# A change to a kernel

A Trainium2 kernel in raw Bass. Each change is traced through the code before it is run; then its result is given, and at the end why.

## The inputs

From the reference program:

~~~python
D_MODEL = 2048
BATCH = 1
SEQ = 256
DEPTH = 2
HEAD_DIM = 128
A_WIDTH = D_MODEL // 2
A_GROUPS = A_WIDTH // 128
CHUNK = 128
B_HEADS = (D_MODEL // 2) // HEAD_DIM
B_WIDTH = B_HEADS * HEAD_DIM
DILATED_PAIRS = ((128, 1), (512, 4), (2048, 16))
ATT_BLOCK = 128
C_HEADS = D_MODEL // HEAD_DIM
C_WIDTH = C_HEADS * HEAD_DIM
D_FF = 4 * D_MODEL
N_EVEN = (DEPTH + 1) // 2
N_ODD = DEPTH // 2
RMS_EPS = 1e-6
LN_EPS = 1e-5
kernel_name = "hybrid_gmlp_dilated_stickbreak_trunk"
_drawn_inputs = setup_inputs
def setup_inputs(seed: int = 0) -> dict:
    key = jax.random.key(seed)
    ks = jax.random.split(key, 16)
    f32 = jnp.float32
    def nrm(k, shape, scale):
        return jax.random.normal(k, shape, f32) * scale
    def gain(k, shape):
        return 1.0 + 0.02 * jax.random.normal(k, shape, f32)
    return {
        "x": jax.random.normal(ks[0], (BATCH, SEQ, D_MODEL), f32),
        "norm_pre_mix": gain(ks[1], (DEPTH, D_MODEL)),
        "norm_post_mix": gain(ks[2], (DEPTH, D_MODEL)),
        "norm_pre_ffn": gain(ks[3], (DEPTH, D_MODEL)),
        "norm_post_ffn": gain(ks[4], (DEPTH, D_MODEL)),
        "ab_w_in": nrm(ks[5], (N_EVEN, D_MODEL, 2 * A_WIDTH + 3 * B_WIDTH), D_MODEL ** -0.5),
        "sgu_ln_g": gain(ks[6], (N_EVEN, A_WIDTH)),
        "sgu_ln_b": nrm(ks[7], (N_EVEN, A_WIDTH), 0.02),
        "sgu_w": nrm(ks[8], (N_EVEN, A_GROUPS, CHUNK, CHUNK), CHUNK ** -0.5),
        "sgu_b": 1.0 + nrm(ks[9], (N_EVEN, A_GROUPS, CHUNK), 0.1),
        "ab_w_out": nrm(ks[10], (N_EVEN, A_WIDTH + B_WIDTH, D_MODEL), (A_WIDTH + B_WIDTH) ** -0.5),
        "sb_w_in": nrm(ks[11], (N_ODD, D_MODEL, 3 * C_WIDTH), D_MODEL ** -0.5),
        "sb_w_out": nrm(ks[12], (N_ODD, C_WIDTH, D_MODEL), C_WIDTH ** -0.5),
        "ffn_w1": nrm(ks[13], (DEPTH, D_MODEL, D_FF), D_MODEL ** -0.5),
        "ffn_w2": nrm(ks[14], (DEPTH, D_FF, D_MODEL), D_FF ** -0.5),
    }
def setup_inputs(seed=0):
    import zlib
    import numpy as np
    out = dict(_drawn_inputs(seed))
    spreads = {}
    factors = {'norm_post_mix': 2.941,
     'norm_pre_ffn': 3.245,
     'norm_post_ffn': 10.363,
     'sgu_ln_g': 6.931,
     'sgu_ln_b': 7.124}
    for name, (base, spread) in spreads.items():
        noise = np.random.default_rng([zlib.crc32(name.encode()), seed]).standard_normal(out[name].shape)
        drawn = base * np.exp(spread * noise) if base else spread * noise
        out[name] = __import__('jax').numpy.asarray(drawn.astype(out[name].dtype))
    for name, factor in factors.items():
        out[name] = (out[name] * factor).astype(out[name].dtype)
    return out
~~~

## The kernel

This version passes the check below. Parts that the changes do not touch are left out, as marked.

~~~python
from contextlib import ExitStack
import numpy as np
import concourse.bass as bass
from concourse import mybir
F32 = mybir.dt.float32
F32R = mybir.dt.float32r
ALU = mybir.AluOpType
ACT = mybir.ActivationFunctionType
AX = mybir.AxisListType
P = 128
T = 256
TB = T // P
D = 2048
KT = D // P
NC = 512
TICKS = KT // 2
QUARTERS = 4
RING = 4
# ... lines 19 to 27 left out
HG = 4
# ... lines 29 to 33 left out
TRI = 3 * P
FAR = 1e30
ROW_HALVES = [(b, slice(h * D // 2, (h + 1) * D // 2)) for b in range(TB) for h in range(2)]
X_PARTS = 4
STORES_SP = ((0, 0, 4, 2), (0, 4, 8, 4), (1, 0, 4, 6), (1, 4, 6, 7), (1, 7, 8, 9))
STORE_ACT = (1, 6, 7, 8)
U_IN0, U_OUT0, U_FFN0, U_IN1, U_OUT1, U_FFN1, UNITS = 0, 10, 14, 46, 58, 62, 94
OUT_ORDER = ([(u, s) for u in range(3) for s in range(6)] + [(u, s) for u in range(3) for s in (6, 7)]
             + [(3, s) for s in range(8)])
OUT_BUF = [0, 1, 2, 0]
OUT_POST = {20: 0, 22: 1, 24: 2}
GATE, GATE_HI, GATE_LO = (5, 7, 10, 12), (6, 9, 11, 13), (6, 9, 11, 13)
# ... lines 46 to 51 stand in the diff
    p = np.arange(P)[:, None]
    j = np.arange(P)[None, :]
    dist = np.concatenate([p - j, p + P - j, p - j], axis=1)
    causal = dist >= 0
    count = (causal & (dist <= 128)).astype(np.float32) + (causal & (dist % 4 == 0)) + (causal & (dist % 16 == 0))
    far = np.where(count > 0, dist, FAR)
    strict = p < j
    keep = np.concatenate([strict, np.ones((P, P), bool), strict], axis=1)
    mask = np.where(keep, 0.0, -FAR)
    suffix = np.where(p >= j, -1.0, 0.0)
    return np.concatenate([suffix, -np.ones((P, P)), far, count, mask], axis=1).astype(np.float32)
def trunk_kernel(nc, x_in, pre_mix, post_mix, pre_ffn, post_ffn, ab_w_in, ln_g, ln_b, sgu_w, sgu_b,
                 ab_w_out, sb_w_in, sb_w_out, ffn_w1, ffn_w2, shapes, out):
    ctx = ExitStack()
    with ctx:
        def sb(name, shape, dt=F32):
            return ctx.enter_context(nc.sbuf_tensor(name, shape, dt))
        def sem(name):
            return ctx.enter_context(nc.semaphore(name))
        x_sb = sb("x_sb", [P, TB, D])
        y_sb = sb("y_sb", [P, TB, D])
# ... lines 73 to 79 left out
        cst = sb("cst", [P, 3 * TRI + 3 * P])
        gpre = sb("gpre", [P, 4 * KT])
        qT = sb("qT", [P, HG, T])
        kT = sb("kT", [P, HG, T])
        v_sb = sb("v_sb", [P, TB, NC])
        soft_hi = sb("soft_hi", [P, 2, TRI], F32R)
        soft_lo = sb("soft_lo", [P, 2, TRI], F32R)
        sum_mats = sb("sum_mats", [P, 2 * P], F32R)
        zs = sb("zs", [P, HG, TRI])
        tmp = sb("tmp", [P, HG, TRI])
        ssy = sb("ssy", [P, TB, 4])
        ssx = sb("ssx", [P, TB, 2])
        rst = sb("rst", [P, 10])
# ... lines 93 to 95 left out
        bn = sb("bn", [P, TB, 2, 6])
        bna = sb("bna", [P, TB, 2])
        mx = sb("mx", [P, 2, HG])
        den = sb("den", [P, 2, HG])
        rden = sb("rden", [P, 2, HG])
        ps = ctx.enter_context(nc.psum_tensor("ps", [P, 8, 512], F32))
        ident = cst[:, 0:P]
        far_c, count_c, mask_c = (cst[:, 3 * P + i * TRI:3 * P + (i + 1) * TRI] for i in range(3))
        act_hi, act_lo = act_pair[:, :, 0, :], act_pair[:, :, 1, :]
        va_n = y_sb[:, 0, :].rearrange("p (b c) -> p b c", b=TB)
        uT = y_sb[:, 1, :].rearrange("p (f t) -> p f t", t=T)
        sgu_nat = v_sb[:, :, :].rearrange("p b (g j) -> p (b g) j", j=P)
        sgu_bb = v_sb[:, :, :].rearrange("p b (g j) -> p (b g) j", j=P)
        sgu_wT = zs[:, :, :].rearrange("p h c -> p (h c)")[:, 0:GROUPS * P].rearrange("p (g i) -> p g i", i=P)
        gain_rows = tmp[0:4 * KT, HG - 1, 0:P]
        q_flat, k_flat = (t[:, :, :].rearrange("p h t -> p (h t)").rearrange("p (b n) -> p b n", b=TB)
                          for t in (qT, kT))
        relu_tok, sq_tok, sq_T = q_flat, k_flat, qT
        q_tok, k_tok = k_flat, y_sb[:, 0, 0:T * HG].rearrange("p (b n) -> p b n", b=TB)
        junk = tmp[:, 0:HG, :].rearrange("p h c -> p (h c)")
        junk_x = zs[:, 0:HG, :].rearrange("p h c -> p (h c)")
# ... lines 117 to 142 left out
        post_done = sem("post_done")
# ... lines 144 to 163 left out
        s_elo0 = sem("s_elo0")
        s_ehi = sem("s_ehi")
        s_elo = sem("s_elo")
        s_y0 = sem("s_y0")
        f_relu, f_sq, f_turned, f_hi, f_half = (sem(n) for n in ("f_relu", "f_sq", "f_turned", "f_hi", "f_half"))
        s_ln = sem("s_ln")
        s_mix, s_sgt, s_gate, s_ghi, s_glo = (sem(n) for n in ("s_mix", "s_sgt", "s_gate", "s_ghi", "s_glo"))
        s_turned = sem("s_turned")
        s_sc = sem("s_sc")
        s_zs = sem("s_zs")
# ... lines 174 to 181 stand in the diff
        s_sp = sem("s_sp")
        s_sums = sem("s_sums")
        s_sphi = sem("s_sphi")
        s_splo = sem("s_splo")
        s_S = sem("s_S")
        s_e = sem("s_e")
        s_a = sem("s_a")
        s_o = sem("s_o")
        s_ohi = sem("s_ohi")
        s_olo = sem("s_olo")
        def store(engine, b, first, end, done):
            engine.wait_ge(s_xupd, 2 * X_PARTS * 3 + done)
            cols = slice(first * D // (2 * X_PARTS), end * D // (2 * X_PARTS))
# ... lines 195 to 197 left out
        def _(sp):
# ... lines 199 to 215 left out
            def load_gain(gain, layer, free_after):
                sp.wait_ge(post_done, free_after)
# ... lines 218 to 259 left out
            sp.dma_start(v_sb[:, :, :].rearrange("p b n -> p (b n)"),
# ... lines 261 to 277 left out
        def _(pool):
            nc.gpsimd.memset(rs_bc[:, :], 0.0).then_inc(s_warm, 1)
            nc.gpsimd.memset(neg_half[:, :], -0.5).then_inc(s_half, 1)
            nc.gpsimd.memset(ident, 0.0).then_inc(s_zero, 1)
            pool.wait_ge(s_zero, 1)
            nc.gpsimd.affine_select(out=ident, in_=ident, compare_op=ALU.not_equal, fill=1.0, base=0,
# ... lines 284 to 286 left out
            def power(cols):
# ... lines 288 to 290 left out
                nc.gpsimd.tensor_tensor(rst[:, cols], rst[:, cols], neg_half[:, 0:cols.stop - cols.start], ALU.pow
# ... lines 292 to 306 left out
        def _(act):
            def conv(u, t):
# ... lines 309 to 315 left out
                nc.scalar.activation(w_hi[:, t % RING, :, :], w_raw[:, t // 2, h:h + 2, :], ACT.Copy
# ... lines 317 to 322 left out
            def unit(u, post, extras=None, first=1):
                for t in range(first, TICKS):
                    for f in (extras or {}).get(t, []):
                        f()
                    conv_at(u, t)
                post()
                for f in (extras or {}).get(TICKS, []):
                    f()
                if not (isinstance(u, int) and u == UNITS - 1):
                    conv(u + 1, 4)
            def unit_finished(u):
                act.wait_ge(pe_ticks, 8 * u + 8)
            def nothing():
                pass
            def split_pair(k, j, part):
                for i in range(2):
                    kt = 2 * j + i
                    last = nc.scalar.activation(act_hi[:, kt, part], ps[:, x_bank(k, j), i * T + part.start:i * T + part.stop],
                                                ACT.Copy, scale=gpre[:, k * KT + kt:k * KT + kt + 1])
# ... lines 342 to 359 left out
            def first_fill():
                def first_kt(kt, landed, done):
                    act.wait_ge(landed, 16)
                    nc.scalar.activation(w_hi[:, kt // 2, kt % 2, :], w_raw[:, 0, kt, :], ACT.Copy).then_inc(done, 1)
# ... lines 364 to 401 left out
                if k < 4:
                    conv(u, 0)
                    conv(u, 1)
                    split_block0(k, 0)
                ready(1)
                square_y(source[1], 3, 1)
                if k < 4:
                    conv(u, 2)
                    split_block0(k, 1)
                    fill(k, u)
# ... lines 412 to 429 stand in the diff
                act.wait_ge(s_zs, 4 * grp + (L0_HEADS + 2 * b + 2))
                nc.scalar.activation(t, z, ACT.Abs).then_inc(s_ab, 1)
                act.wait_ge(s_ab, 3 * pair + 1)
                nc.scalar.activation(t, t, ACT.Exp, scale=-1.0).then_inc(s_ab, 1)
                act.wait_ge(s_ab, 3 * pair + 2)
                nc.scalar.activation(t, t, ACT.Ln, bias=1.0).then_inc(s_ab, 1)
            def l1_soft_hi(b, grp):
                act.wait_ge(s_sp, 2 * grp + (b + 1))
                if b == 1:
                    act.wait_ge(s_S, 2 * grp + 1)
                nc.scalar.activation(soft_hi[:, :, :], tmp[:, 2 * b:2 * b + 2, :], ACT.Copy).then_inc(s_sphi, 1)
            def l1_weights(b, grp):
                z = zs[:, 2 * b:2 * b + 2, :]
                act.wait_ge(s_e, 2 * grp + (b + 1))
                nc.scalar.activation(z, z, ACT.Exp).then_inc(s_a, 1)
            def l1_extras(grp):
                return {1: [lambda: l1_logs(0, grp)], 3: [lambda: l1_logs(1, grp)], 4: [lambda: l1_soft_hi(0, grp)],
# ... lines 447 to 455 stand in the diff
                        act.wait_ge(s_yg, 6 * (u0 == U_OUT1) + 2 * c + 1)
                    square_y(ps[:, 2 * OUT_BUF[c] + b, :], c, b)
            def out_phase(u0, extras, k):
                for t in range(1, 28):
                    for f in extras.get(t, []):
                        f()
                    if t in OUT_POST:
                        act.wait_ge(pe_ticks, 8 * u0 + t)
                        sum_squares_psum(u0, OUT_POST[t])
                    conv_at(u0 + t // 8, t % 8)
# ... lines 466 to 470 left out
                transition(k, u0 + 4, [ps[:, b, :] for b in range(TB)], ready)
            def ffn(u0, layer):
                f0 = 16 * layer
                def squares_of(g, j):
                    u, f = u0 + 8 * g + j, f0 + 4 * g + j
                    unit_finished(u)
                    act.wait_ge(post_done, u)
                    if isinstance(g, int) and g == 0 and j == 0:
                        act.wait_ge(s_pow, POWERS_TO_X[2 * layer + 1])
                    for b in range(TB):
                        last = nc.scalar.activation(relu_tok[:, b, :], ps[:, 2 * (j % 2) + b, :], ACT.Relu,
                                                    scale=rst[:, 6 + b:7 + b])
# ... lines 483 to 485 left out
                def split_hi(g, j):
                    act.wait_ge(f_turned, f0 + 4 * g + (j + 1))
                    for i in range(0, 4, 2):
                        nc.scalar.activation(hid_hi[:, 4 * j + i:4 * j + i + 2, :], sq_T[:, i:i + 2, :], ACT.Copy
                                             ).then_inc(f_hi, 1)
                def group_up(g):
                    for j in range(4):
                        unit(u0 + 8 * g + j, lambda: squares_of(g, j), {3: [lambda: split_hi(g, j - 1)]} if j else None)
                def group_down(g):
                    unit(u0 + 8 * g + 4, nothing, {3: [lambda: split_hi(g, 3)]})
                    with act.Fori(1, 4) as j:
                        unit(u0 + 8 * g + 4 + j, nothing)
# ... lines 498 to 503 left out
                total = [junk[:, b * NC:(b + 1) * NC] for b in range(TB)]
# ... lines 505 to 510 left out
                for j in range(3):
                    def post(j=j):
                        for b in range(TB):
                            act.wait_ge(s_ysum, 6 * layer + 2 * j + b + 1)
                            square_y(total[b], j, b)
                    unit(u + j, post, {3: [lambda: split_hi(FGROUPS - 1, 3)]} if j == 0 else None)
                for t in range(1, 4):
                    conv_at(u + 3, t)
                transition(2 * layer + 2, u + 4, [ps[:, HELD + b, :] for b in range(TB)], ready)
            def load_gain_rows(i, g, l, signal):
                act.dma_start(tmp[i * KT:(i + 1) * KT, HG - 1, 0:P], g[l].rearrange("(k p) -> k p", p=P)
# ... lines 522 to 526 left out
            nc.scalar.activation(gpre[:, 0:KT], ps[:, 0, 0:KT], ACT.Copy).then_inc(s_prep, 1)
# ... lines 528 to 530 left out
            def gelu_v(j):
                unit_finished(j)
                act.wait_ge(s_pow, 1)
                for b in range(TB):
                    last = nc.scalar.activation(va_n[:, b, j * NC:(j + 1) * NC], ps[:, 2 * j + b, :], ACT.Gelu,
                                                scale=rst[:, 6 + b:7 + b])
                last.then_inc(act_post, 1)
            def gelu_u(j):
                unit_finished(2 + j)
                for b in range(TB):
                    last = nc.scalar.activation((q_flat, k_flat)[j][:, b, :], ps[:, 2 * j + b, :], ACT.Gelu,
                                                scale=rst[:, 6 + b:7 + b])
                last.then_inc(act_post, 1)
            def gate_hi(m):
                act.wait_ge(s_gate, m + 1)
                nc.scalar.activation(hid_hi[:, 2 * m:2 * m + 2, :],
                                     gated[m % 2], ACT.Copy).then_inc(s_ghi, 1)
            def small_parts():
                act.wait_ge(s_prepT, 2)
                nc.scalar.activation(gpre[:, KT:4 * KT], ps[:, 5, KT:4 * KT], ACT.Copy).then_inc(s_prep, 1)
            unit(0, lambda: gelu_v(0), first=4)
            unit(1, lambda: gelu_v(1), {6: [small_parts]})
# ... lines 553 to 559 stand in the diff
                act.wait_ge(s_cst, 16)
                nc.scalar.activation(sum_mats[:, :], cst[:, P:3 * P], ACT.Copy).then_inc(s_sums, 1)
            qkv_group(U_IN1, {9: [suffix_matrices]})
            for g in range(1, L1_GROUPS):
                qkv_group(U_IN1 + 3 * g, l1_extras(g - 1))
            out_phase(U_OUT1, l1_extras(L1_GROUPS - 1), 3)
            ffn(U_FFN1, 1)
            store(act, *STORE_ACT)
        @block.vector
        def _(dve):
            steps, powers = [0], [0]
            def chain(ins):
                steps[0] += 1
                ins.then_inc(s_dve, 1)
                dve.wait_ge(s_dve, steps[0])
# ... lines 575 to 584 left out
            def unit(u, post, extras=None, first=1):
                for t in range(first, TICKS):
                    for f in (extras or {}).get(t, []):
                        f()
                    conv_at(u, t)
                post()
                for f in (extras or {}).get(TICKS, []):
                    f()
                if not (isinstance(u, int) and u == UNITS - 1):
                    conv(u + 1, 4)
            def unit_finished(u):
                dve.wait_ge(pe_ticks, 8 * u + 8)
            def rsqrt(dst, src, scale, eps):
                nc.vector.tensor_scalar(dst, src, scale, eps, ALU.mult, ALU.add).then_inc(s_mean, 1)
# ... lines 599 to 609 left out
            def update_cols(b, cols):
                nc.vector.scalar_tensor_tensor(x_sb[:, b, cols], y_sb[:, b, cols], rst[:, 2 + b:3 + b],
# ... lines 612 to 649 left out
            def mean_x(k):
                dve.wait_ge(s_ssx, 4 * (k + 1))
                chain(nc.vector.tensor_reduce(rst[:, 4:6], ssx[:, :, :], AX.X, ALU.add))
                return raise_power(nc.vector.tensor_scalar(rst[:, 6:8], rst[:, 4:6], 1.0 / D, RMS_EPS,
                                                           ALU.mult, ALU.add))
            def turn(dst, src, squares):
                for n in squares:
                    tp, fq = n // 4, n % 4
                    rows = src[32 * tp:32 * tp + 32, :, :].rearrange("p b (h q f) -> p b h q f", h=4, q=4)
                    cols = dst[32 * fq:32 * fq + 32, :, :].rearrange("p h (b q t) -> p b h q t", b=TB, q=4)
                    last = nc.vector.transpose(cols[:, :, :, tp, :], rows[:, :, :, fq, :])
                return last
            def turns(plan, dst, src):
                at, extras = 0, {}
                for t, n in plan.items():
                    extras[t] = [lambda a=at, n=n: turn(dst, src, range(a, a + n))]
                    at += n
                return extras
            def merged(*plans):
                every = {}
                for plan in plans:
                    for t, f in plan.items():
                        every[t] = every.get(t, []) + f
                return every
            def transition(k, u, take):
                dve.wait_ge(s_ssy, 8 * (k - 1) + 6)
                chain(nc.vector.tensor_reduce(rst[:, 0:2], ssy[:, :, 0:3], AX.X, ALU.add))
                chain(nc.vector.tensor_scalar(rst[:, 0:2], rst[:, 0:2], 1.0 / D, RMS_EPS, ALU.mult, ALU.add))
                def mean_y(b):
                    dve.wait_ge(s_ssy, 8 * (k - 1) + 7 + b)
                    return raise_power(nc.vector.tensor_scalar(rst[:, 2 + b:3 + b], ssy[:, b, 3:4], 1.0 / D,
                                                               rst[:, b:b + 1], ALU.mult, ALU.add))
# ... lines 682 to 696 left out
                dve.sem_inc(post_done, 1)
# ... lines 698 to 707 left out
            def l0_scores(h, head):
                dve.wait_ge(s_sc, head + 1)
                dve.wait_ge(s_cst, 16)
                nc.vector.scalar_tensor_tensor(zs[:, h, :], far_c, -(2.0 ** -(head + 1)), ps[:, 4 + h, 0:TRI],
                                               ALU.mult, ALU.add).then_inc(s_zs, 1)
            def halves(t):
                return t[:, :, 0:P], t[:, :, P:TRI]
            def l0_max(grp):
                dve.wait_ge(s_zs, 4 * grp + 4)
                for i, z in enumerate(halves(zs)):
                    nc.vector.tensor_reduce(mx[:, i, :], z, AX.X, ALU.max).then_inc(s_sm, 1)
            def l0_less_max(grp):
                dve.wait_ge(s_sm, 4 * grp + 2)
                for i, z in enumerate(halves(zs)):
                    m = mx[:, i, :].unsqueeze(2).broadcast_to([P, HG, z.shape[2]])
                    nc.vector.tensor_tensor(z, z, m, ALU.subtract).then_inc(s_sm, 1)
            def l0_count(grp):
                dve.wait_ge(s_ex, grp + 1)
                chain(nc.vector.tensor_tensor(zs[:, :, :], zs[:, :, :],
                                              count_c.unsqueeze(1).broadcast_to([P, HG, TRI]), ALU.mult))
            def l0_normalise(grp):
                for i, z in enumerate(halves(zs)):
                    chain(nc.vector.tensor_reduce(den[:, i, :], z, AX.X, ALU.add))
                chain(nc.vector.reciprocal(rden[:, :, :], den[:, :, :]))
# ... lines 732 to 746 stand in the diff
                nc.vector.tensor_tensor(hid_lo[:, bass.ds(tile, 2), :], ps[:, 6 + b, :].rearrange("p (h t) -> p h t", t=T),
                                        hid_hi[:, bass.ds(tile, 2), :].bitcast(F32), ALU.subtract).then_inc(s_olo, 1)
# ... lines 749 to 756 stand in the diff
            def l1_softplus(b, grp):
                dve.wait_ge(s_ab, 6 * grp + 3 * b + 3)
                t = tmp[:, 2 * b:2 * b + 2, :]
                nc.vector.scalar_tensor_tensor(t, zs[:, 2 * b:2 * b + 2, :], 0.0, t, ALU.max, ALU.add).then_inc(s_sp, 1)
            def l1_exponent(b, grp):
                dve.wait_ge(s_S, 2 * grp + (b + 1))
                for z, sums in ((zs[:, 2 * b:2 * b + 2, 0:T], ps[:, 6, :]), (zs[:, 2 * b:2 * b + 2, T:TRI], ps[:, 7, 0:T])):
                    last = nc.vector.tensor_tensor(z, z, sums.rearrange("p (h t) -> p h t", h=2), ALU.add)
                last.then_inc(s_e, 1)
            def l1_soft_lo(b, grp):
                dve.wait_ge(s_sphi, 2 * grp + (b + 1))
                nc.vector.tensor_tensor(soft_lo[:, :, :], tmp[:, 2 * b:2 * b + 2, :], soft_hi[:, :, :].bitcast(F32), ALU.subtract
                                        ).then_inc(s_splo, 1)
            def l1_extras(grp):
                return {3: [lambda: l1_softplus(0, grp)], 6: [lambda: l1_softplus(1, grp), lambda: l1_soft_lo(0, grp)],
# ... lines 772 to 779 stand in the diff
                                                       ALU.mult, *(() if factor is None else (ALU.mult,)))
                    last.then_inc(post_done, 1)
                    if i < 2:
                        dve.wait_ge(post_done, u + (i + 1))
                k_turns = turns(TURNS_K, kT, k_tok)
                k_turns[20] = [lambda: turn(kT, k_tok, range(12, 16)).then_inc(s_turned, 1)]
                extras = merged(extras, turns(q_plan, qT, q_tok), k_turns,
                                {24: [lambda h=h: scores(h) for h in range(HG)]})
                for i, post in enumerate((lambda: scaled(0, q_tok, SCALE), lambda: scaled(1, k_tok),
                                          lambda: scaled(2, v_sb))):
                    unit(u + i, post, {t - 8 * i: f for t, f in extras.items() if 8 * i < t <= 8 * i + 8})
            def out_phase(u0, extras, k):
                def post(c, t):
                    dve.wait_ge(pe_ticks, 8 * u0 + t)
                    dve.wait_ge(s_gp, 16 * k)
                    cols = slice(c * NC, (c + 1) * NC)
                    for b in (1, 0):
                        if b == 0:
                            dve.wait_ge(s_ssy, 8 * (k - 1) + 2 * c + 1)
                        ins = nc.vector.tensor_tensor(y_sb[:, b, cols], ps[:, 2 * OUT_BUF[c] + b, :], gpost[:, cols],
# ... lines 800 to 803 left out
                    dve.sem_inc(post_done, 1)
                for t in range(1, 28):
                    for f in extras.get(t, []):
# ... lines 807 to 817 left out
            def ffn(u0, layer):
                f0 = 16 * layer
                def turn_squares(g, j):
                    dve.wait_ge(f_sq, f0 + 4 * g + (j + 1))
                    turn(sq_T, sq_tok, range(0, 6))
                def turned(g, j):
                    def split_lo():
                        for i, done in ((0, f_half), (2, post_done)):
# ... lines 826 to 829 left out
                    return {1: [lambda: turn(sq_T, sq_tok, range(6, 11))],
                            2: [lambda: turn(sq_T, sq_tok, range(11, 16)).then_inc(f_turned, 1)], 3: [split_lo]}
                def group_up(g):
                    for j in range(4):
                        unit(u0 + 8 * g + j, lambda: turn_squares(g, j), turned(g, j - 1) if j else None)
                def add_y(g, j):
                    u = u0 + 8 * g + 4 + j
                    if j < 3:
                        unit_finished(u)
                    dve.wait_ge(post_done, u)
                    if j == 3:
                        dve.sem_inc(post_done, 1)
                        return
                    ys = y_sb[:, :, j * NC:(j + 1) * NC]
                    nc.vector.tensor_tensor(ys, ys, bank2(j % 2), ALU.add).then_inc(post_done, 1)
                def group_down(g):
                    for j in range(4):
                        unit(u0 + 8 * g + 4 + j, lambda: add_y(g, j), turned(g, 3) if j == 0 else None)
# ... lines 848 to 856 left out
                total = [junk[:, b * NC:(b + 1) * NC] for b in range(TB)]
# ... lines 858 to 868 left out
                for j in range(3):
                    def post(j=j):
                        unit_finished(u3 + j)
                        dve.wait_ge(post_done, u3 + j)
                        for b in range(TB):
                            complete(j, b)
                        gained(j, 0)
                        gained(j, 1).then_inc(post_done, 1)
                    unit(u3 + j, post, turned(FGROUPS - 1, 3) if j == 0 else None)
                for t in range(1, 4):
                    conv_at(u3 + 3, t)
                def take(b, step):
                    if step == 0:
                        if b == 0:
                            dve.wait_ge(post_done, u3 + 3)
                    else:
                        if b == 0:
                            dve.wait_ge(s_block0, k)
                        else:
                            unit_finished(u3 + 3)
# ... lines 889 to 898 left out
            def stats_v(j):
                dve.wait_ge(act_post, j + 1)
                for b in range(TB):
                    last = nc.vector.bn_stats(bn[:, b, j, :], va_n[:, b, j * NC:(j + 1) * NC])
                last.then_inc(post_done, 1)
            def layernorm_v(step):
                if step == 0:
                    dve.wait_ge(post_done, 2)
                    for b in range(TB):
                        chain(nc.vector.bn_aggr(bna[:, b, :], bn[:, b, :, :]))
                    rsqrt(rst[:, 8:10], bna[:, :, 1], 1.0, LN_EPS)
                    for b in range(TB):
                        nc.vector.tensor_scalar(va_n[:, b, :], va_n[:, b, :], bna[:, b, 0:1], rst[:, 8 + b:9 + b],
                                                ALU.subtract, ALU.mult).then_inc(s_ln, 1)
                else:
                    dve.wait_ge(s_ln, step + 1)
                    dve.wait_ge(s_sgub, 32)
                    g = (lng_b if step == 1 else lnb_b).unsqueeze(1).broadcast_to([P, TB, A_W])
                    nc.vector.tensor_tensor(va_n, va_n, g, ALU.mult if step == 1 else ALU.add).then_inc(s_ln, 1)
            def turn_sgu(first):
                if first == 0:
                    dve.wait_ge(s_tril, 1)
                    dve.wait_ge(s_ssx, 4)
                for n in range(first, first + 4):
# ... lines 923 to 926 left out
                if first == 12:
# ... lines 928 to 930 left out
            def turns_u(j):
                dst, src = uT[:, 4 * j:4 * j + 4, :], (q_flat, k_flat)[j]
                plan = turns({t: 4 for t in range(1, 5)}, dst, src)
                return {**plan, 4: [lambda: turn(dst, src, range(12, 16)).then_inc(post_done, 1)]}
            mixed = junk[:, 0:512].rearrange("p (g c i) -> p g c i", g=2, i=P)
            def gate(m):
                dve.wait_ge(s_mix, m + 1)
                dve.wait_ge(post_done, 4)
# ... lines 939 to 941 left out
                bias = sgu_bb[:, 2 * m:2 * m + 2, :].unsqueeze(2).broadcast_to([P, 2, TB, P])
# ... lines 943 to 946 left out
                                        uT[:, 2 * m:2 * m + 2, :], ALU.mult).then_inc(s_gate, 1)
            def gate_lo(m):
                dve.wait_ge(s_ghi, m + 1)
                nc.vector.tensor_tensor(hid_lo[:, 2 * m:2 * m + 2, :], gated[m % 2],
                                        hid_hi[:, 2 * m:2 * m + 2, :].bitcast(F32), ALU.subtract).then_inc(s_glo, 1)
            mean_x(0)
            unit(0, lambda: stats_v(0), first=4)
            unit(1, lambda: stats_v(1), {t: [lambda t=t: turn_sgu(4 * t - 16)] for t in range(4, 8)})
            unit(2, lambda: turn_u(0), {1 + i: [lambda i=i: layernorm_v(i)] for i in range(3)})
            unit(3, lambda: turn_u(1), turns_u(0))
# ... lines 957 to 963 stand in the diff
            for g in range(1, L1_GROUPS):
                qkv_group(U_IN1 + 3 * g, l1_extras(g - 1), TURNS_L1, lambda h, g=g: l1_scores(h, g))
            out_phase(U_OUT1, l1_extras(L1_GROUPS - 1), 3)
            ffn(U_FFN1, 1)
        @block.tensor
        def _(pe):
            def mm(dst, lhsT, rhs, start, stop):
                return nc.tensor.matmul(dst, lhsT, rhs, start=start, stop=stop, skip_group_check=True)
            def tick_tokens(buf, s, slot, hi, lo, ready, hi_done=(), opens=True):
                pe.wait_ge(lo_ready, ready)
                for i in range(2):
                    kt = 2 * s + i
                    for b in range(TB):
                        dst, tok = ps[:, 2 * buf + b, :], slice(b * P, (b + 1) * P)
                        if b not in hi_done:
                            mm(dst, hi[:, kt, tok], w_hi[:, slot, i, :], opens and kt == 0, False)
                        mm(dst, hi[:, kt, tok], w_lo[:, slot, i, :], False, False)
                        last = mm(dst, lo[:, kt, tok], w_hi[:, slot, i, :], False, kt == KT - 1)
                last.then_inc(pe_ticks, 1)
            def closing_ticks(buf, u, k):
                for b in range(TB):
                    for s in range(4, TICKS):
# ... lines 986 to 992 left out
                        for i in range(2):
                            kt = 2 * s + i
                            dst, tok, slot = ps[:, 2 * buf + b, :], slice(b * P, (b + 1) * P), s % RING
                            mm(dst, hid_hi[:, kt, tok], w_hi[:, slot, i, :], False, False)
                            mm(dst, hid_hi[:, kt, tok], w_lo[:, slot, i, :], False, False)
                            last = mm(dst, hid_lo[:, kt, tok], w_hi[:, slot, i, :], False, kt == KT - 1)
# ... lines 999 to 1002 left out
            def first_ticks():
                def products(s, i, act, w):
                    for b in range(TB):
# ... lines 1006 to 1008 left out
                def first_pair(j):
                    pe.wait_ge(s_x[j], 16)
                    for b in range(TB):
# ... lines 1012 to 1014 left out
                for i in range(2):
                    for b in range(TB):
                        last = nc.tensor.transpose(ps[:, X_BANK[i], i * T + b * P:i * T + (b + 1) * P],
                                                   x_sb[:, b, i * P:(i + 1) * P], ident)
# ... lines 1019 to 1059 left out
            def opening_ticks(k, u, buf):
# ... lines 1061 to 1072 left out
                for i in range(2):
                    for b in range(TB):
# ... lines 1075 to 1077 left out
                for i in range(2):
                    for b in range(TB):
                        last = mm(ps[:, 2 * buf + b, :], act_lo[:, 2 + i, b * P:(b + 1) * P], w_hi[:, 1, i, :], False, False)
                last.then_inc(pe_ticks, 1)
            def unit(u, buf, hi=act_hi, lo=act_lo, fresh=None, extras=None, before=None, closing=None, opens=True):
                need = u if fresh is not None else u - 1
                if not (isinstance(need, int) and need <= 0):
                    pe.wait_ge(post_done, need)
                if fresh == 0:
                    first_ticks()
                elif fresh is not None:
                    opening_ticks(fresh, u, buf)
                for s in range({None: 0, 0: 3}.get(fresh, 2), TICKS):
                    for f in (extras or {}).get(s, []):
                        f()
                    if fresh is not None:
                        late_transposes(fresh, s)
                        pe.wait_ge(s_elo, 8 * fresh + s + 1)
                    if closing and s == 4:
                        closing_ticks(buf, u, closing)
                        break
                    if before is not None:
                        before(s)
                    tick_tokens(buf, s, s % RING, hi, lo, 8 * u + (s + 1), (0,) if fresh and s == 2 else (), opens)
            def transpose_pair(k, j, b):
                for i in range(2):
                    kt = 2 * j + i
                    last = nc.tensor.transpose(ps[:, x_bank(k, j), i * T + b * P:i * T + (b + 1) * P],
                                               x_sb[:, b, kt * P:(kt + 1) * P], ident)
                return last
            def transposes(k, u):
# ... lines 1109 to 1113 left out
                pe.wait_ge(post_done, u - 1)
# ... lines 1115 to 1125 left out
                pe.wait_ge(post_done, u)
# ... lines 1127 to 1155 left out
                        pe.wait_ge(s_elo, 8 * k + j - 5)
                    if k == 0 or j >= 6:
                        transpose_pair(k, j, 0)
                    transpose_pair(k, j, 1).then_inc(s_tr, 1)
            def l0_scores(grp):
                pe.wait_ge(s_turned, grp + 1)
                if grp == 0:
                    pe.wait_ge(s_sgt, 4)
                else:
                    pe.wait_ge(s_olo, 2)
# ... lines 1166 to 1178 stand in the diff
                    mm(ps[:, 6 + b, i * T:(i + 1) * T], v_sb[:, 0, vh], w[:, i, 0:T], i == 0, False)
# ... lines 1180 to 1191 stand in the diff
                for h in range(HG):
                    mm(ps[:, 4 + h, 0:T], kT[:, h, 0:P], qT[:, h, :], True, True)
                    mm(ps[:, 4 + h, T:TRI], kT[:, h, P:T], qT[:, h, P:T], True, True).then_inc(s_sc, 1)
            def l1_suffix(b, grp):
                pe.wait_ge(s_splo, 2 * grp + (b + 1))
                pe.wait_ge(s_sums, 1)
                pe.wait_ge(s_zs, 4 * grp + (L0_HEADS + 4))
                if b == 1:
                    pe.wait_ge(s_e, 2 * grp + 1)
                early = ps[:, 6, :]
# ... lines 1202 to 1204 left out
                for z, first in ((soft_hi, True), (soft_lo, False)):
                    mm(early, suffix_r, z[:, :, 0:T], first, False)
                    mm(early_q1, ones_r, z[:, :, T:TRI], False, not first)
                    last = mm(late, suffix_r, z[:, :, T:TRI], first, not first)
                last.then_inc(s_S, 1)
            def l1_values(grp):
                pe.wait_ge(s_a, 2 * grp + 2)
                for b in range(2):
                    values(b, zs[:, 2 * b:2 * b + 2, :])
# ... lines 1214 to 1216 left out
            def qkv_group(u, extras, fresh=None):
                for i in range(3):
                    unit(u + i, (u + i) % 2, fresh=fresh if i == 0 else None,
                         extras={t - 8 * i: f for t, f in extras.items() if 8 * i <= t < 8 * i + 8})
            def out_phase(u0, extras, ready, third_free):
                for t, (u, s) in enumerate(OUT_ORDER):
                    for f in extras.get(t, []):
                        f()
                    if s == 0:
                        pe.wait_ge(post_done, u0 + (-1, 0, 0, 1)[u])
# ... lines 1227 to 1235 left out
            def ffn(u0, k):
                def up(g, first=0):
                    for j in range(first, 4):
                        unit(u0 + 8 * g + j, j % 2)
                def down(g, first=False, last=False):
                    def squares_ready(s):
                        if s in (0, 2, 4):
                            pe.wait_ge(post_done, u0 + 8 * g + (s // 2 + 1))
                        if s == 6:
                            pe.wait_ge(f_half, 8 * (k - 1) + 4 * g + 4)
                        if s == 7:
                            pe.wait_ge(post_done, u0 + 8 * g + 4)
                    for j in range(4):
                        unit(u0 + 8 * g + 4 + j, HELD // 2 if j == 3 else j % 2, hid_hi, hid_lo, before=squares_ready,
                             closing=k + 1 if last and j == 3 else None, opens=j < 3 or first)
                unit(u0, 0, fresh=k)
                up(0, 1)
                down(0, first=True)
# ... lines 1254 to 1265 left out
            nc.tensor.transpose(ps[:, 0, 0:KT], gain_rows[0:KT], ident[0:KT, 0:KT]).then_inc(s_prepT, 1)
            def small_parts():
                pe.wait_ge(s_rows, 48)
                nc.tensor.transpose(ps[:, 5, 0:4 * KT], gain_rows, ident[0:4 * KT, 0:4 * KT]).then_inc(s_prepT, 1)
            def mix(m):
# ... lines 1271 to 1275 left out
                for i in range(2):
                    g = 2 * m + i
                    for c in range(TB):
# ... lines 1279 to 1281 left out
            unit(0, 0, fresh=0)
            unit(1, 1, extras={5: [small_parts]})
            unit(2, 0)
            unit(3, 1)
            qkv_group(4, {t: [lambda m=m: mix(m)] for m, t in enumerate(MIX)})
            qkv_group(7, l0_extras(0))
# ... lines 1288 to 1291 left out
            out_phase(U_OUT0, l0_extras(1), ready0, (s_zs, L0_HEADS))
# ... lines 1293 to 1295 left out
            qkv_group(U_IN1, {}, fresh=2)
            for g in range(1, L1_GROUPS):
                qkv_group(U_IN1 + 3 * g, l1_extras(g - 1))
# ... lines 1299 to 1304 left out
def kernel(**inputs):
# ... lines 1306 to 1314 left out
    for name, a in arrays.items():
# ... lines 1316 to 1320 left out
~~~

## The check

Each version is built for the chip and then run in the instruction-level simulator with its race detector on. The run must end, and the outputs must be finite and agree with the reference within bounds. A version can fail by a data race, a semaphore race, a deadlock, NaN or inf, wrong values, a read of memory that it has not written, or a refusal by the build. The simulator fills memory that was never written with NaN and refuses most reads of bytes that still belong to an earlier tile.

## Change 1, to the kernel above

~~~diff
--- before.py
+++ after.py
@@ -46,6 +46,8 @@
 MIX = (1, 2, 8, 9)
 TURNS_GATE = {9: 3, 11: 2, 13: 3, 14: 4, 15: 4}
 TURNS_L0 = {11: 4, 12: 4, 13: 4, 14: 4}
+TURNS_L0_LATE = {12: 2, 13: 2, 14: 4, 15: 4, 16: 4}
+VALUES_L0 = (15, 13)
 TURNS_L1 = {9: 2, 10: 2, 11: 4, 12: 2, 13: 4, 14: 2}
 TURNS_K = {17: 4, 18: 4, 19: 4, 20: 4}
 def shape_constants():
@@ -174,8 +176,6 @@
         s_sm = sem("s_sm")
         s_ex = sem("s_ex")
         s_pn = sem("s_pn")
-        s_pT = sem("s_pT")
-        s_pc = sem("s_pc")
         s_pturned = sem("s_pturned")
         s_wturned = sem("s_wturned")
         s_ab = sem("s_ab")
@@ -412,18 +412,13 @@
             def l0_exp(grp):
                 act.wait_ge(s_sm, 4 * grp + 4)
                 nc.scalar.activation(zs[:, :, :], zs[:, :, :], ACT.Exp).then_inc(s_ex, 1)
-            def l0_copy_pT(n):
-                act.wait_ge(s_pT, n + 1)
-                b = 2 * (n % 2)
-                nc.scalar.activation(tmp[:, b:b + 2, :], ps[:, 4 + b:6 + b, 0:TRI], ACT.Copy).then_inc(s_pc, 1)
             def o_hi(n, b, tile):
                 act.wait_ge(s_o, n + 1)
                 nc.scalar.activation(hid_hi[:, bass.ds(tile, 2), :],
                                      ps[:, 6 + b, :].rearrange("p (h t) -> p h t", t=T), ACT.Copy).then_inc(s_ohi, 1)
             def l0_extras(grp):
-                copies = {8: [lambda: l0_copy_pT(2 * grp), lambda: l0_copy_pT(2 * grp + 1)]} if grp == 0 else {}
-                return {3: [lambda: l0_exp(grp)], **copies,
-                        (10, 13)[grp]: [lambda: o_hi(2 * grp, 0, 8 + 4 * grp), lambda: o_hi(2 * grp + 1, 1, 8 + 4 * grp + 2)]}
+                return {3: [lambda: l0_exp(grp)],
+                        VALUES_L0[grp]: [lambda: o_hi(2 * grp, 0, 8 + 4 * grp), lambda: o_hi(2 * grp + 1, 1, 8 + 4 * grp + 2)]}
             def l1_logs(b, grp):
                 pair = 2 * grp + b
                 z, t = zs[:, 2 * b:2 * b + 2, :], tmp[:, 2 * b:2 * b + 2, :]
@@ -447,9 +442,15 @@
                         9: [lambda: l1_soft_hi(1, grp)], 10: [lambda: l1_weights(0, grp)],
                         13: [lambda: l1_weights(1, grp)],
                         15: [lambda: o_hi(2 * grp + 4, 0, 4 * grp), lambda: o_hi(2 * grp + 5, 1, 4 * grp + 2)]}
-            def qkv_group(u, extras):
+            def scaled(u, dst):
+                unit_finished(u)
+                act.wait_ge(post_done, u)
+                for b in range(TB):
+                    last = nc.scalar.activation(dst[:, b, :], ps[:, 2 * (u % 2) + b, :], ACT.Copy, scale=rst[:, 6 + b:7 + b])
+                last.then_inc(post_done, 1)
+            def qkv_group(u, extras, posts=(nothing, nothing, nothing)):
                 for i in range(3):
-                    unit(u + i, nothing, {t - 8 * i: f for t, f in extras.items() if 8 * i < t <= 8 * i + 8})
+                    unit(u + i, posts[i], {t - 8 * i: f for t, f in extras.items() if 8 * i < t <= 8 * i + 8})
             def sum_squares_psum(u0, c):
                 for b in range(TB):
                     if b:
@@ -553,7 +554,7 @@
             for j in range(2):
                 unit(2 + j, lambda j=j: gelu_u(j))
             qkv_group(4, {t: [lambda m=m: gate_hi(m)] for m, t in enumerate(GATE_HI)})
-            qkv_group(7, l0_extras(0))
+            qkv_group(7, l0_extras(0), (nothing, lambda: scaled(8, k_tok), lambda: scaled(9, v_sb)))
             out_phase(U_OUT0, l0_extras(1), 1)
             ffn(U_FFN0, 0)
             def suffix_matrices():
@@ -732,15 +733,15 @@
                 for i, z in enumerate(halves(zs)):
                     m = rden[:, i, :].unsqueeze(2).broadcast_to([P, HG, z.shape[2]])
                     nc.vector.tensor_tensor(z, z, m, ALU.mult).then_inc(s_pn, 1)
-            def turn_p(first):
+            def turn_p(grp, first, end):
                 if first == 0:
-                    dve.wait_ge(s_pn, 4)
-                for n in range(first, first + 4):
+                    dve.wait_ge(s_pn, 2 * grp + 2)
+                for n in range(first, end):
                     q4, k4 = n // 4, n % 4
                     rows = zs[32 * q4:32 * q4 + 32, :, :].rearrange("p h (c k f) -> p (h c) k f", c=3, k=4)
                     cols = tmp[32 * k4:32 * k4 + 32, :, :].rearrange("p h (c q t) -> p (h c) q t", c=3, q=4)
                     last = nc.vector.transpose(cols[:, :, q4, :], rows[:, :, k4, :])
-                if first == 12:
+                if end == 16:
                     last.then_inc(s_pturned, 1)
             def o_lo(n, b, tile):
                 dve.wait_ge(s_ohi, n + 1)
@@ -749,8 +750,9 @@
             def l0_extras(grp):
                 return {1: [lambda: l0_max(grp)], 2: [lambda: l0_less_max(grp)], 4: [lambda: l0_count(grp)],
                         5: [lambda: l0_normalise(grp)],
-                        **({t: [lambda t=t: turn_p(4 * t - 24)] for t in range(6, 10)} if grp else {}),
-                        (10, 13)[grp]: [lambda: o_lo(2 * grp, 0, 8 + 4 * grp), lambda: o_lo(2 * grp + 1, 1, 8 + 4 * grp + 2)]}
+                        **({t: [lambda t=t: turn_p(1, 4 * t - 24, 4 * t - 20)] for t in range(6, 10)} if grp else
+                           {t: [lambda t=t: turn_p(0, 2 * t - 12, 2 * t - 10)] for t in range(6, 14)}),
+                        VALUES_L0[grp]: [lambda: o_lo(2 * grp, 0, 8 + 4 * grp), lambda: o_lo(2 * grp + 1, 1, 8 + 4 * grp + 2)]}
             def l1_scores(h, grp):
                 dve.wait_ge(s_sc, 4 * grp + (L0_HEADS + h + 1))
                 nc.vector.tensor_tensor(zs[:, h, :], ps[:, 4 + h, 0:TRI], mask_c, ALU.add).then_inc(s_zs, 1)
@@ -772,8 +774,12 @@
                         9: [lambda: l1_exponent(0, grp)], 10: [lambda: l1_soft_lo(1, grp)],
                         12: [lambda: l1_exponent(1, grp)],
                         15: [lambda: o_lo(2 * grp + 4, 0, 4 * grp), lambda: o_lo(2 * grp + 5, 1, 4 * grp + 2)]}
-            def qkv_group(u, extras, q_plan, scores):
+            def qkv_group(u, extras, q_plan, scores, by_act=()):
                 def scaled(i, dst, factor=None):
+                    if i in by_act:
+                        if i < 2:
+                            dve.wait_ge(post_done, u + (i + 1))
+                        return
                     unit_finished(u + i)
                     for b in range(TB):
                         last = nc.vector.tensor_scalar(dst[:, b, :], ps[:, 2 * ((u + i) % 2) + b, :], rst[:, 6 + b:7 + b], factor,
@@ -957,7 +963,7 @@
             gates = merged({t: [lambda m=m: gate(m)] for m, t in enumerate(GATE)},
                            {t: [lambda m=m: gate_lo(m)] for m, t in enumerate(GATE_LO)})
             qkv_group(4, merged(turns_u(1), gates), TURNS_GATE, lambda h: l0_scores(h, h))
-            qkv_group(7, l0_extras(0), TURNS_L0, lambda h: l0_scores(h, 4 + h))
+            qkv_group(7, l0_extras(0), TURNS_L0_LATE, lambda h: l0_scores(h, 4 + h), (1, 2))
             out_phase(U_OUT0, l0_extras(1), 1)
             ffn(U_FFN0, 0)
             qkv_group(U_IN1, {7: [lambda: dve.wait_ge(s_pow, POWERS_TO_X[2])]}, TURNS_L0, lambda h: l1_scores(h, 0))
@@ -1166,13 +1172,6 @@
                 for h in range(HG):
                     mm(ps[:, 4 + h, 0:P], qT[:, h, 0:P], kT[:, h, 0:P], True, True)
                     mm(ps[:, 4 + h, P:TRI], qT[:, h, P:T], kT[:, h, :], True, True).then_inc(s_sc, 1)
-            def l0_pT(grp):
-                pe.wait_ge(s_pn, 2 * grp + 2)
-                for h in range(HG):
-                    for c in range(3):
-                        last = nc.tensor.transpose(ps[:, 4 + h, c * P:(c + 1) * P], zs[:, h, c * P:(c + 1) * P], ident)
-                    if h % 2:
-                        last.then_inc(s_pT, 1)
             def values(b, w):
                 for i in range(2):
                     vh = slice((2 * b + i) * P, (2 * b + i + 1) * P)
@@ -1180,12 +1179,12 @@
                     last = mm(ps[:, 6 + b, i * T + P:(i + 1) * T], v_sb[:, 1, vh], w[:, i, T:TRI], False, True)
                 last.then_inc(s_o, 1)
             def l0_values(grp):
-                pe.wait_ge(*((s_pc, 2), (s_pturned, 1))[grp])
+                pe.wait_ge(s_pturned, grp + 1)
                 for b in range(2):
                     values(b, tmp[:, 2 * b:2 * b + 2, :])
             def l0_extras(grp):
-                return {0: [lambda: l0_scores(grp)], **({} if grp else {8: [lambda: l0_pT(grp)]}),
-                        (10, 13)[grp]: [lambda: l0_values(grp)]}
+                return {0: [lambda: l0_scores(grp)],
+                        VALUES_L0[grp]: [lambda: l0_values(grp)]}
             def l1_scores(grp):
                 pe.wait_ge(s_turned, grp + 3)
                 pe.wait_ge(s_olo, 2 * grp + 4)
~~~

### Trace

1. The hunks, in order.
 - Constants: `TURNS_L0_LATE`, with q turns 2+2+4+4+4 = 16, and `VALUES_L0 = (15, 13)`.
 - Semaphores `s_pT` and `s_pc` go.
 - ACT extras: `l0_copy_pT` (PSUM banks 4..7 to `tmp`) goes. `o_hi` of group 0 moves from 10 to 15.
 - ACT `scaled` and `posts`: reads banks 2*(u%2)+b and `rst[:, 6:8]`, writes `dst`, increments `post_done`.
 - ACT call for units 7..9: unit 8 to `k_tok`, unit 9 to `v_sb`.
 - DVE `turn_p(grp, first, end)`: `zs` to `tmp`, waits on `s_pn`, increments `s_pturned`.
 - DVE extras: group 0 turns two squares at each of t = 6..13, and `o_lo` moves to 15.
 - DVE `qkv_group` gains `by_act`, and the unit-7 group uses `TURNS_L0_LATE` and `(1, 2)`.
 - PE: `l0_pT` goes, `l0_values` waits on `s_pturned`, and values of group 0 run at 15.

2. Do the new turns cover every square? Group 0: `turn_p(0, 2 * t - 12, 2 * t - 10)` gives (0,2) at t=6, (6,8) at t=9 and (14,16) at t=13. Group 1: `turn_p(1, 4 * t - 24, 4 * t - 20)` gives (0,4), (4,8), (8,12), (12,16). Only `end == 16` increments, so `s_pturned` reaches 1, then 2, and PE waits `grp + 1`. The first call waits `s_pn >= 2 * grp + 2`: 2, then 4. Each group has two `s_pn` increments, so the counts match. The views write the transposed blocks that group 1 already used.

3. Is `tmp` free at t=6 of the unit-7 group? Earlier contents are `gain_rows`, which PE transposes in unit 1, and `mixed`, used by the gates. DVE has since passed `unit_finished(6)`, which covers the PE reads. The gate values have passed `gate_lo`, the last at t=13 of the previous group, behind `s_ghi`. The definition of `gated` is left out, but its ACT reader precedes `s_ghi` 4, on which DVE waited. No printed reader of `tmp` remains. For group 1, `turn_p(1, 0, 4)` rewrites `tmp` after PE values of group 0. DVE waited on `s_ohi`, ACT on `s_o`, and PE raised that on the final value products. Closed.

4. Is `zs` safe? It holds probabilities until t=13. It is next written by `l0_scores` at t=24, after `dve.wait_ge(s_sc, head + 1)` with head 4. PE issues those scores only after `pe.wait_ge(s_olo, 2)`, and that chain runs back through values to `s_pturned`. Closed.

5. PSUM banks 4..7 without the `s_pT` and `s_pc` waits. Group 0 scores are read by DVE with `s_zs` increments, and `l0_max` waits `s_zs >= 4`. The chain `s_sm`, `s_ex`, `s_pn`, `s_pturned` leads to PE writing banks 6 and 7 in `values`. Scores of group 1 overwrite banks 4..7 after `s_olo` 2, which follows both readers of banks 6 and 7. No two engines meet on one bank there.

6. Can the later values deadlock? The printed loops put t=15 at unit 8, position 7, on PE, ACT and DVE alike. PE stops before tick 7 for `s_pturned` 1. DVE gives it in the extras at position 5, before its `conv_at(8, 5)`. The body of `conv_at` is left out. The form `conv(u + 1, 4)` with a ring of 4 fits conversion four ticks ahead, so position 5 would need nothing later than tick 4 from PE. ACT and DVE then wait for `s_o` and `s_ohi` at position 7, after PE has issued the values. The order PE, ACT, DVE has no cycle.

7. The handover of `post_done`. Unit 7's DVE post raises it to 8 and waits for 8. ACT `scaled(8)` waits `pe_ticks >= 72` and `post_done >= 8`, then raises it to 9. DVE with i=1 waits `7 + 2 = 9`. ACT `scaled(9)` waits 80 and 9, and raises it to 10. DVE returns at i=2 with no increment. PE needs 8 for unit 9, then `u0 + (-1, 0, 0, 1)[u]`, which is 9 for unit 10 and 10 for units 11 and 12.
 Can DVE's next increment meet ACT's tenth? That post waits `pe_ticks >= 80 + 20`, and those ticks follow PE's wait for 10. The increments are ordered, one engine after the other.

8. Data written by ACT. Unit 8 reads banks 0 and 1, unit 9 banks 2 and 3. PE rewrites banks 0 and 1 behind 9, and banks 2 and 3 behind 10. `ACT.Copy` with a `[P, 1]` scale pointer stands in `split_pair`; it reads PSUM and writes fp32 SBUF, which ScalarE may do. ACT already waited `s_pow >= 1` for `rst[:, 6:8]`. The DVE `scaled(1, k_tok)` and `scaled(2, v_sb)` had no factor, so the values agree.
 `v_sb` is overwritten only after `pe_ticks` 80. The group 0 values are issued in unit 8 and matmuls complete in program order, so the reads are over. Group 1 values, at out tick 13, follow PE's wait for 10 at index 6.

9. Which memory are the token buffers? `q_tok, k_tok = k_flat, y_sb[...]`: `q_tok` is the bytes of `kT`, and `k_tok` is `y_sb`. ACT's `k_tok` write follows `post_done` 8, which DVE raised after its group 0 k turns. DVE's k turns at 17 follow its wait for 9, so the new cross-engine read is ordered. `qT` and `kT` of group 0 were read by scores that DVE awaited through `s_sc`.

10. The late q plan puts squares 12..15 at t=16. With i=1 that key is `TICKS`, run after `post()`. These turns read `k_flat`; at t=17 the k turns write `kT`, the same bytes. Previously the last q turn came before a DVE post whose completion DVE awaited; now the `post_done` 9 wait comes first and no printed self-wait separates the pair.
 Is that a race? It is a read followed by a write on one engine. The Trainium skill's Vector engine page calls VectorE a strict FIFO and says the next op normally waits for the pipe to empty, but a next op that is not held may start earlier. Its stale cases are all read-after-write; the later op's outputs leave the pipeline behind the earlier op's inputs. A `conv(9, 4)` also stands between the two turns. There is no completed-write dependency here, so the order of one stream protects it. How strictly the detector treats this pair is not fixed by any printed line, so a residual risk stays.

11. Are q turns complete when PE reads? `s_turned` rises on the k turn at t=20, behind every q turn on the in-order DVE, with waits between. The result feeds scores at out tick 0. The hidden tiles 8..11 of group 0 are first needed at out ticks 4 and 5, and `s_olo` 2 was awaited at out tick 0, so the move from 10 to 15 does not expose them.

12. The counts, banks and handovers agree, and no cycle was found. The riskiest access is the k turn at t=17 over bytes the q turn at t=16 reads, closed only by the in-order DVE stream. The riskiest cross-engine access is ACT's `k_tok` write, closed by `dve.wait_ge(post_done, u + (i + 1))`. The forecast is a pass, with the main doubt a reported data race at that pair.

Verdict before the run: it passes the check (chance of passing: 82 in 100).

### Result

The version failed with a data race.

~~~text
RaceCondition: Single-core race (core 0)
WRITE(kT) without proper synchronization with prior op READ(kT) which is DVE instruction #242, but this WRITE is only synchronized with DVE instructions through #238.
Prior Instruction I-4054 : DVE StreamTranspose out=[dt.float32@qT_set+32:[[1024, 32], [128, 2], [256, 4], [1, 32]]] in=[dt.float32@kT_set+32768:[[1024, 32], [128, 8], [1, 32]]] 
Current Instruction I-4078 : DVE StreamTranspose out=[dt.float32@kT_set+32768:[[1024, 32], [128, 2], [256, 4], [1, 32]]] in=[dt.float32@y_sb_set+32:[[4096, 32], [128, 8], [1, 32]]] 
~~~

## Trying a fix

Step 10 named this pair: DVE #242, square 4 of the t=16-ending q plan, reads `kT`; the k turn at t=17 overwrites it. Likely #238 raised `s_pturned`, DVE's last completion behind `post_done` 9. A self-wait on the final q turn is missing; other groups keep DVE's own.

~~~diff
--- before.py
+++ after.py
@@ -790,5 +790,8 @@
                 k_turns = turns(TURNS_K, kT, k_tok)
                 k_turns[20] = [lambda: turn(kT, k_tok, range(12, 16)).then_inc(s_turned, 1)]
-                extras = merged(extras, turns(q_plan, qT, q_tok), k_turns,
+                q_turns, end = turns(q_plan, qT, q_tok), max(q_plan)
+                if by_act:
+                    q_turns[end] = [lambda: chain(turn(qT, q_tok, range(16 - q_plan[end], 16)))]
+                extras = merged(extras, q_turns, k_turns,
                                 {24: [lambda h=h: scores(h) for h in range(HG)]})
                 for i, post in enumerate((lambda: scaled(0, q_tok, SCALE), lambda: scaled(1, k_tok),
~~~

`chain` makes DVE wait for square 15, and so for every earlier q turn, before any k turn writes `kT`. The awaited turn depends on no later instruction, so no cycle arises, and `steps` keeps the `s_dve` count. The other handovers run through `s_pturned`, `s_turned` and `post_done`. The remaining risk is a second race in left-out lines that the first report hid; a pass is likely. Chance of passing: 90 in 100.

The patched version passed the check.

The run confirms that a self-wait on the last q turn cures the reported race, and the check reports no second one; the patched version was not run on a chip. The change stays whole, with the q plan still ending at t=16. DVE gives up issuing `conv(9, 4)` before square 15 completes. Naming #238 as the raiser of `s_pturned` was a guess that rests on the left-out `conv_at`; the run does not test it. The try's "Step 10 named this pair" is too wide: step 10 named the buffer and the turns at t=16 and t=17, while the reported read, square 4, is issued at t=14.

## Why change 1 failed

By the message, queue order is not credited: a DVE write over bytes that an earlier DVE instruction reads needs a wait that reaches the read, or an explicit drain between the two. Formerly the q turns ended at t=14, and DVE's own `scaled(1, k_tok)` increment and wait after them supplied it. The late plan also puts squares 12..15 after that post, so keeping DVE's increment there would not have covered those four.

On a chip, the Trainium skill's Vector page holds an instruction whose output start quadrant changes until all earlier ones finish. Square 5 writes quadrant 1 after square 4 wrote quadrant 0. By that model only the checker objects; no chip run is shown.

The trace in hindsight. Step 10 went wrong. It saw the shared bytes and the lost self-wait, then closed the pair with "the order of one stream protects it", leaving the detector's treatment as a residual risk. The kernel's own `chain`, with `ins.then_inc(s_dve, 1)` and `dve.wait_ge(s_dve, steps[0])`, is a same-engine completion wait and should have given that doubt more weight. The patched version uses it.

The step also looked only at squares 12..15 at t=16. The turns at t=14 and t=15 precede the `post_done` wait and are not covered by it either: ACT's `scaled` waits only for `post_done` 8 and PE's ticks. Following those increments back would have shown it.

Its hardware argument stopped at in-order output; the quadrant rule for held instructions is the firmer support. The strict FIFO that it cites stands on the Trainium skill's TensorE page, not on the Vector engine page. Step 12 repeated the closure, though it named the turns at t=16 and t=17 as the main doubt.

To carry over. When work moves from one engine to another, or to the other side of a wait, list the same-engine orderings that the old increment and wait gave for free, aliased buffers included. Check that the new increment, or another wait, still implies completion of each earlier read or write before a conflicting access to its bytes.
